# A change to a kernel

A Trainium2 kernel in Tile. Each change is traced through the code before it is run; then its result is given, and at the end why.

## The inputs

From the reference program:

~~~python
D_MODEL = 2048
BATCH = 1
SEQ = 512
DEPTH = 1
N_MIXERS = 3
PLE_DIM = 256
D_FF = 4 * D_MODEL
CHUNK = 64
EPS = 1e-6
GLA_HEADS = 4
GLA_DK = D_MODEL // 2 // GLA_HEADS
GLA_DV = D_MODEL // GLA_HEADS
GLA_GATE_RANK = 16
GLA_GATE_NORM = 16.0
HGRN_EXPAND = 128
HGRN_HEADS = D_MODEL // HGRN_EXPAND
HGRN_DK = HGRN_EXPAND
HGRN_DV = D_MODEL // HGRN_HEADS
SSM_EXPAND = 2
SSM_DINNER = SSM_EXPAND * D_MODEL
SSM_HEADDIM = 64
SSM_HEADS = SSM_DINNER // SSM_HEADDIM
SSM_GROUPS = 8
SSM_STATE = 128
SSM_CONV = 4
SSM_CONV_DIM = SSM_DINNER + 2 * SSM_GROUPS * SSM_STATE
N_GLA = len(range(0, DEPTH, N_MIXERS))
N_HGRN = len(range(1, DEPTH, N_MIXERS))
N_SSM = len(range(2, DEPTH, N_MIXERS))
kernel_name = 'hybrid_gla_hgrn2_mamba2_trunk'
~~~

The reference program's inputs, by name, type and shape:

~~~text
x: float32 [1, 512, 2048]
p: float32 [1, 1, 512, 256]
norm_mix: float32 [1, 2048]
norm_mlp: float32 [1, 2048]
norm_ple: float32 [1, 2048]
norm_final: float32 [2048]
w_up: float32 [1, 2048, 8192]
w_down: float32 [1, 8192, 2048]
w_ple_proj: float32 [1, 256, 2048]
w_ple_gate: float32 [1, 2048, 2048]
gla_w_in: float32 [1, 2048, 6160]
gla_w_gk2: float32 [1, 16, 1024]
gla_b_gk: float32 [1, 1024]
gla_gn: float32 [1, 512]
gla_w_out: float32 [1, 2048, 2048]
hgrn_lb_logits: float32 [1, 2048]
hgrn_w_in: float32 [0, 2048, 8192]
hgrn_gn: float32 [0, 128]
hgrn_w_out: float32 [0, 2048, 2048]
ssm_w_in: float32 [0, 2048, 10304]
ssm_conv_w: float32 [0, 4, 6144]
ssm_conv_b: float32 [0, 6144]
ssm_dt_bias: float32 [0, 64]
ssm_a_log: float32 [0, 64]
ssm_d: float32 [0, 64]
ssm_norm: float32 [0, 4096]
ssm_w_out: float32 [0, 4096, 2048]
~~~

## The kernel

This version passes the check below. Parts that the changes do not touch are left out, as marked.

~~~python
from contextlib import ExitStack
import numpy as np
import concourse.bass as bass
import concourse.tile as tile
from concourse import mybir
from concourse._compat import with_exitstack
F32 = mybir.dt.float32
F32R = mybir.dt.float32r
U8 = mybir.dt.uint8
I32 = mybir.dt.int32
AF = mybir.ActivationFunctionType
ALU = mybir.AluOpType
P = 128
T = 512
D = 2048
DFF = 8192
NK = D // P
NTT = T // P
H = 4
DK = 256
DV = 512
RANK = 16
PLE = 256
EPS = 1e-6
QUARTERS = (16, 4, 1)
REGIONS = ((0, 96), (96, 160), (160, 192))
NKP = NK // 2
HT = T // 2
NG = DFF // 256
SLICES = (3, 3, 3, 3, 4)
PLAIN = (0, 3, 7)
_INS = [
    "x", "p", "norm_mix", "norm_mlp", "norm_ple", "norm_final", "w_up", "w_down",
    "w_ple_proj", "w_ple_gate", "gla_w_in", "gla_w_gk2", "gla_b_gk", "gla_gn", "gla_w_out",
]
def shape_constants():
    ident = np.eye(P, dtype=np.float32)
    restart = np.ones((P, T), np.float32)
    restart[:, ::P] = 0.0
    s = np.arange(P)[:, None]
    masks = []
    for h in QUARTERS:
        m = np.zeros((P, 2, 192), np.float32)
        for i, (a, b) in enumerate(REGIONS):
            blk = np.arange(b - a) // ((3 - i) * h)
            m[:, :, a:b] = ((s // (4 * h) == blk) & (s % (4 * h) // h == i))[:, None, :]
        masks.append(m.reshape(P, -1))
    masks.append(np.tile(np.eye(P, dtype=np.float32), (1, NTT)))
    return ident, restart, np.ascontiguousarray(np.concatenate(masks, axis=1))
@with_exitstack
def trunk_kernel(ctx, tc, a, out):
    nc = tc.nc
    const = ctx.enter_context(tc.tile_pool(name="const", bufs=1))
    wpool = ctx.enter_context(tc.tile_pool(name="wpool", bufs=1))
    spool = ctx.enter_context(tc.tile_pool(name="spool", bufs=34))
    small = ctx.enter_context(tc.tile_pool(name="small", bufs=8))
    scope = ExitStack()
    acon = scope.enter_context(tc.tile_pool(name="acon", bufs=1))
    apool = scope.enter_context(tc.tile_pool(name="apool", bufs=2))
    mm = ctx.enter_context(tc.tile_pool(name="mm", bufs=6, space=bass.MemoryType.PSUM))
    at = ctx.enter_context(tc.tile_pool(name="at", bufs=2, space=bass.MemoryType.PSUM))
    dram = ctx.enter_context(tc.tile_pool(name="dram", bufs=1, space=bass.MemoryType.DRAM))
    def slot(shape, name, dtype=F32):
        return spool.tile(shape, dtype, tag="s", name=name)
    def tiny(shape, name):
        return small.tile(shape, F32, tag="tiny", name=name)
    def bank(name):
        return mm.tile([P, 512], F32, tag="mm", name=name)
    def abank(name):
        return at.tile([P, 512], F32, tag="at", name=name)
    ident = const.tile([P, P], F32, name="ident")
    nc.sync.dma_start(ident, a["c_ident"])
    ones = const.tile([P, P], F32, name="ones")
    nc.vector.memset(ones, 1.0)
    VOFF = {}
    vcols = const.tile([P, 64], F32, name="vcols")
    off = 0
    for n in ("norm_mix", "norm_mlp", "norm_ple", "gla_b_gk", "gla_gn"):
        VOFF[n] = off
        off += a[n].shape[1] // P
    vrows = [const.tile([n, P], F32, name=f"vrows{b}") for b, n in enumerate((16, off - 16))]
    for n in VOFF:
        k = a[n].shape[1] // P
        eng, dst = (nc.scalar, vrows[0]) if n == "norm_mix" else (nc.gpsimd, vrows[1][VOFF[n] - 16:VOFF[n] - 16 + k, :])
        eng.dma_start(dst, a[n].rearrange("o (k p) -> (o k) p", p=P))
    def vec_columns(b):
        n, o = ((16, 0), (off - 16, 16))[b]
        ps = bank(f"ps_vec{b}")
        nc.tensor.transpose(out=ps[:, :n], in_=vrows[b], identity=ident[:n, :n])
        nc.vector.tensor_copy(vcols[:, o:o + n], ps[:, :n])
    def vec(n, k):
        return vcols[:, VOFF[n] + k:VOFF[n] + k + 1]
    restart = acon.tile([P, T], F32, name="restart")
    masks = acon.tile([P, 384 * len(QUARTERS) + T], U8, name="masks")
    att_diag = acon.tile([P, T], F32, name="att_diag")
    warm = bank("ps_warm")
    for _ in range(9):
        nc.tensor.matmul(warm[:, :P], lhsT=ones, rhs=ones, start=True, stop=True)
    xT_d = dram.tile([NK, P, T], F32, name="xT_d")
    gated_d = dram.tile([NK, P, T], F32, name="gated_d")
    h_d = dram.tile([NKP, P, 2, T], F32, name="h_d")
    z_d = dram.tile([NG, P, 2, T], F32, name="z_d")
    wpool.tile([P, 2048], F32, tag="raw", name="raw_size", bufs=3)
    def wtile(shape, tag, name, dtype=F32):
        return wpool.tile(shape, dtype, tag=tag, name=name, bufs={"raw": 3, "whi": 4, "wlo": 4, "ld": 2}[tag])
    def load_w(src, shape, name):
        raw = wtile(shape, "raw", f"raw_{name}")
        nc.sync.dma_start(raw, src)
        hi = wtile(shape, "whi", f"whi_{name}", F32R)
        nc.scalar.copy(hi, raw)
        lo = wtile(shape, "wlo", f"wlo_{name}", F32R)
        nc.vector.tensor_tensor(out=lo, in0=raw, in1=hi.bitcast(F32), op=ALU.subtract)
        return hi, lo
    def w_rows(w, k0, nk, c0, nc_):
        return w[k0 * P:(k0 + nk) * P, c0:c0 + nc_].rearrange("(k p) c -> p k c", p=P)
    def mm3(ps, wa, wb, first, last):
        nc.tensor.matmul(ps, lhsT=wa[0], rhs=wb[0], start=first, stop=False)
        nc.tensor.matmul(ps, lhsT=wa[0], rhs=wb[1], start=False, stop=False)
        nc.tensor.matmul(ps, lhsT=wa[1], rhs=wb[0], start=False, stop=last)
    def hl(t):
        return t[:, 0, :], t[:, 1, :]
    def step(bg):
        if bg is not None:
            next(bg, None)
    def proj_a(w, k0, xs, c0, ncols, evac, bg=None, name="pa"):
        n = len(xs)
        for g in range(ncols // 256):
            pss = [bank(f"ps_{name}{g}_{i}") for i in range(2)]
            for k4 in range(n // 4):
                hi, lo = load_w(w_rows(w, k0 + 4 * k4, 4, c0 + 256 * g, 256), [P, 4, 256], f"{name}{g}_{k4}")
                for kk in range(4):
                    k = 4 * k4 + kk
                    for i in range(2):
                        s = slice(i * P, (i + 1) * P)
                        mm3(pss[i], (hi[:, kk, s], lo[:, kk, s]), hl(xs[k]), k == 0, k == n - 1)
                step(bg)
            for i in range(2):
                evac(2 * g + i, pss[i])
    def proj_b(w, xs, c0, evac, bg=None, name="pb"):
        n = len(xs)
        pss = [bank(f"ps_{name}_{t}") for t in range(NTT)]
        for k2 in range(n // 2):
            hi, lo = load_w(w_rows(w, 2 * k2, 2, c0, 512), [P, 2, 512], f"{name}_{k2}")
            for kk in range(2):
                k = 2 * k2 + kk
                for t in range(NTT):
                    s = slice(t * P, (t + 1) * P)
                    xh, xl = hl(xs[k])
                    mm3(pss[t], (xh[:, s], xl[:, s]), (hi[:, kk, :], lo[:, kk, :]), k == 0, k == n - 1)
            step(bg)
        for t in range(NTT):
            evac(t, pss[t])
    def rstd_of(ssum, n, w, name):
        ms = tiny([P, w], f"ms_{name}")
        nc.vector.tensor_scalar(out=ms, in0=ssum, scalar1=1.0 / n, scalar2=EPS, op0=ALU.mult, op1=ALU.add)
        hb = small.tile([P, w], I32, tag="tiny", name=f"hb_{name}")
        nc.vector.tensor_single_scalar(hb, ms.bitcast(I32), 1, op=ALU.arith_shift_right)
        y = tiny([P, w], f"y0_{name}")
        nc.vector.tensor_scalar(
            out=y.bitcast(I32), in0=hb, scalar1=-1.0, scalar2=float(0x5F3759DF), op0=ALU.mult, op1=ALU.add)
        for i in range(3):
            u = tiny([P, w], f"u{i}_{name}")
            nc.vector.tensor_tensor(out=u, in0=y, in1=y, op=ALU.mult)
            nc.vector.scalar_tensor_tensor(out=u, in0=ms, scalar=-0.5, in1=u, op0=ALU.mult, op1=ALU.mult)
            y2 = tiny([P, w], f"y{i + 1}_{name}")
            nc.vector.scalar_tensor_tensor(out=y2, in0=u, scalar=1.5, in1=y, op0=ALU.add, op1=ALU.mult)
            y = y2
        return y
    def token_sums(sq, name):
        ps = abank(f"ps_ts_{name}")
        for t in range(NTT):
            nc.tensor.matmul(ps[:, t:t + 1], lhsT=sq[:, t * P:(t + 1) * P], rhs=ones[:, :1], start=True, stop=True)
        return ps[:, :NTT]
    def bcast(r, dst, name):
        dg = slot([P, NTT, P], f"dg_{name}")
        nc.vector.tensor_tensor(
            out=dg, in0=ident.unsqueeze(1).broadcast_to([P, NTT, P]),
            in1=r.unsqueeze(2).broadcast_to([P, NTT, P]), op=ALU.mult)
        ps = abank(f"ps_bc_{name}")
        nc.tensor.matmul(ps, lhsT=ones, rhs=dg.rearrange("p a b -> p (a b)"), start=True, stop=True)
        nc.scalar.copy(dst, ps)
    x2 = a["x"].rearrange("o t d -> (o t) d")
    w_in = a["gla_w_in"].rearrange("o k c -> (o k) c")
    rb = const.tile([P, T], F32, name="rb")
    rtok = const.tile([P, NTT], F32, name="rtok")
    rinv = const.tile([P, NTT], F32, name="rinv")
    ssq = const.tile([P, 8, NTT], F32, name="ssq")
    X = [None] * NK
    def load(shape, name):
        return wtile(shape, "ld", name)
    xc = [None] * (NK // 2)
    def x_load(cc):
        xc[cc] = slot([P, NTT, 256], f"x_{cc}")
        nc.sync.dma_start(xc[cc], x2[:, cc * 256:(cc + 1) * 256].rearrange("(j p) c -> p j c", p=P))
    def x_tile(k):
        ps = abank(f"ps_xT{k}")
        for j in range(NTT):
            nc.tensor.transpose(
                out=ps[:, j * P:(j + 1) * P], in_=xc[k // 2][:, j, (k % 2) * P:(k % 2 + 1) * P], identity=ident)
        if k == 0:
            vec_columns(0)
# ... lines 202 to 206 left out
        X[k] = xt
        raw = slot([P, T], f"xr_{k}")
        nc.vector.tensor_copy(raw, ps)
        nc.gpsimd.dma_start(xT_d[k], raw)
    def x_squares(cc):
        junk = slot([P, NTT, 256], f"xsq_{cc}")
        for j in range(NTT):
            nc.scalar.activation(
                out=junk[:, j, :], in_=xc[cc][:, j, :], func=AF.Square, accum_out=ssq[:, cc, j:j + 1])
# ... lines 216 to 220 left out
    def evac_q(h):
        q[h] = slot([P, 2, T], f"q_{h}")
        def f(i, ps):
            nc.vector.scalar_tensor_tensor(
                out=q[h][:, i, :], in0=ps, scalar=DK ** -0.5, in1=rb, op0=ALU.mult, op1=ALU.mult)
        return f
    def evac_k(h):
        k_[h] = slot([P, 2, T], f"k_{h}")
        def f(i, ps):
            nc.vector.tensor_tensor(out=k_[h][:, i, :], in0=ps, in1=rb, op=ALU.mult)
        return f
    ps_lr = bank("ps_lr")
    pss = [bank(f"ps_qk0_{i}") for i in range(4)]
    wqk = [None] * (NK // 4)
    def qk_weights(k4):
        wqk[k4] = [
            load_w(w_rows(w_in, 4 * k4, 4, 1024 * b, 256), [P, 4, 256], f"qk0_{b}_{k4}") for b in range(2)]
    def low_rank(k):
        wt = ws[k // 8][:, k % 8, :]
        if k:
            nc.tensor.matmul(ps_lr[:96, :], lhsT=wt[:, :96], rhs=X[k][:, 1, :], start=False, stop=False)
        nc.tensor.matmul(ps_lr, lhsT=wt, rhs=X[k][:, 0, :], start=k == 0, stop=k == NK - 1)
        if not k:
            nc.tensor.matmul(ps_lr[:96, :], lhsT=wt[:, :96], rhs=X[k][:, 1, :], start=False, stop=False)
    x_load(0)
    x_tile(0)
# ... lines 247 to 251 left out
    for k in range(NK):
        if k % 4 == 1 and k < NK - 3:
            qk_weights(k // 4 + 1)
        for i in range(4):
            hi, lo = wqk[k // 4][i // 2]
            s = slice((i % 2) * P, (i % 2 + 1) * P)
            mm3(pss[i], (hi[:, k % 4, s], lo[:, k % 4, s]), hl(X[k]), k == 0, k == NK - 1)
        if k == 0:
            vec_columns(1)
# ... lines 261 to 263 left out
            for b in range(2):
# ... lines 265 to 268 left out
                for o in (0, 32, 64):
                    nc.scalar.copy(t[:, :, o:o + RANK], src)
                nc.vector.tensor_tensor(out=t[:, :, 96:96 + RANK], in0=src, in1=t[:, :, 0:RANK].bitcast(F32), op=ALU.subtract)
                ws.append(t)
        if k > 1:
            low_rank(k - 2)
        for _ in range(2):
            if ready < NK:
                if ready % 2 == 0 and ready // 2 + 1 < NK // 2:
                    x_load(ready // 2 + 1)
                x_tile(ready)
# ... lines 280 to 282 left out
        if k == 2:
            w2_raw = slot([P, 1024], "w2_raw")
            nc.gpsimd.memset(w2_raw, 0.0)
            for b in (0, 32, 64, 96):
                nc.gpsimd.dma_start(w2_raw[b:b + RANK, :], a["gla_w_gk2"].rearrange("o r c -> (o r) c"))
            W2 = slot([P, 1024], "W2", F32R)
            nc.scalar.copy(W2, w2_raw)
            nc.vector.tensor_tensor(out=W2[64:96, :], in0=w2_raw[64:96, :], in1=W2[64:96, :].bitcast(F32), op=ALU.subtract)
            nc.gpsimd.dma_start(restart, a["c_restart"])
            nc.gpsimd.memset(att_diag, 0.0)
            nm = a["c_masks"].shape[1]
            for o in range(0, nm, 1024):
                w = min(1024, nm - o)
                mf = slot([P, w], f"mask_f{o}")
                nc.gpsimd.dma_start(mf, a["c_masks"][:, o:o + w])
                nc.gpsimd.tensor_copy(masks[:, o:o + w], mf)
        if k == NK - 4:
            ssum = tiny([P, NTT], "ssum_x")
# ... lines 301 to 311 left out
    L = slot([P, T], "L", F32R)
    nc.scalar.copy(L, lrs)
    nc.vector.tensor_tensor(out=L[32:64, :], in0=lrs[32:64, :], in1=L[32:64, :].bitcast(F32), op=ALU.subtract)
    for i in range(2):
        fq(i, pss[i])
    for i in range(2):
        fk(i, pss[2 + i])
    def decay(h):
        yield
        av = slot([P, 2, T], f"za_{h}")
        mn = slot([P, 2, T], f"zm_{h}")
        for d in range(2):
            f = 2 * h + d
            ps = bank(f"ps_z{h}_{d}")
            nc.tensor.matmul(ps, lhsT=W2[:, f * P:(f + 1) * P], rhs=L, start=True, stop=True)
            nc.scalar.activation(out=av[:, d, :], in_=ps, func=AF.Abs, bias=vec("gla_b_gk", f))
            nc.vector.tensor_scalar(
# ... lines 329 to 339 left out
    AH = [None] * 3
    def scores(h):
# ... lines 342 to 354 left out
        yield
        ps = abank(f"ps_l64_{h}")
        for j in range(NTT):
            for d in range(2):
                nc.tensor.matmul(
                    ps[:64, j * 64:(j + 1) * 64], lhsT=e2[:, 0, d * NTT + j], rhs=e2[:, 1, d * NTT + j],
                    start=d == 0, stop=d == 1)
        def put64():
            nc.vector.tensor_copy(
                att_diag.rearrange("p (j t) -> p j t", t=P)[:64, :, 64:],
                ps[:64, :256].rearrange("p (j t) -> p j t", t=64))
        def make(n):
# ... lines 367 to 378 left out
            qt = apool.tile([P, 2, NTT, 192], F32, tag="qt", name=f"qt_{h}_{n}")
            def region(i):
                a, b = REGIONS[i]
                return qt.rearrange("p d j x -> p (d j) x")[:, :, a:b].rearrange(
                    "p g (b f t) -> p g b f t", f=3 - i, t=n)
            def later(x, i):
                return x.rearrange("p d (g b f t) -> p (d g) b f t", g=NTT, f=4, t=n)[:, :, :, i + 1:, :]
# ... lines 386 to 393 left out
        def use(n, kt, qt):
            pss = [abank(f"ps_l{n}_{h}_{b}") for b in range(2)]
            for j in range(NTT):
                for d in range(2):
                    nc.tensor.matmul(
                        pss[j // 2][:, (j % 2) * 192:(j % 2 + 1) * 192], lhsT=kt[:, d, j * P:(j + 1) * P],
                        rhs=qt[:, d, j, :], start=d == 0, stop=d == 1)
            return pss
        def put(n, pss):
            m0 = 384 * QUARTERS.index(n)
            for b in range(2):
                for i, (x, y) in enumerate(REGIONS):
                    def cut(t):
                        return t.rearrange("p (g x) -> p g x", g=2)[:, :, x:y].rearrange(
                            "p g (b f t) -> p g b f t", f=3 - i, t=n)
                    nc.vector.copy_predicated(
                        out=att_diag[:, b * 256:(b + 1) * 256].rearrange(
                            "p (g b f t) -> p g b f t", g=2, f=4, t=n)[:, :, :, i + 1:, :],
                        mask=cut(masks[:, m0:m0 + 384]), data=cut(pss[b][:, :384]))
        made = make(QUARTERS[0])
        yield
        put64()
        yield
        for x, n in enumerate(QUARTERS):
            pss = use(n, *made)
            yield
            put(n, pss)
            if x < 2:
                made = make(QUARTERS[x + 1])
# ... lines 423 to 426 left out
        yield
        psd = abank(f"ps_diag_{h}")
        nc.tensor.matmul(psd, lhsT=ones, rhs=pr[:, 0, :], start=True, stop=True)
        eq = slot([P, 2, T], f"eq_{h}")
# ... lines 431 to 445 left out
        def off(dst, sj, t0, nt):
            for d in range(2):
                nc.tensor.matmul(
                    dst, lhsT=ek[:, d, sj * P:(sj + 1) * P], rhs=eq[:, d, t0 * P:(t0 + nt) * P],
                    start=d == 0, stop=d == 1)
# ... lines 451 to 464 left out
        for j, srcs in parts:
            AH[j] = slot([P, 2, T - j * P], f"AH_{h}_{j}", F32R)
            for s, o in srcs:
                w = s.shape[1]
                nc.scalar.copy(AH[j][:, 0, o:o + w], s)
                nc.vector.tensor_tensor(
                    out=AH[j][:, 1, o:o + w], in0=s, in1=AH[j][:, 0, o:o + w].bitcast(F32), op=ALU.subtract)
        yield
    G = [None] * H
    def evac_v(h):
        v[h] = [None] * NTT
        def f(t, ps):
            r = rtok[:, t:t + 1]
            if t == NTT - 1:
                vt = slot([P, DV], f"v_{h}_{t}")
                nc.scalar.activation(out=vt, in_=ps, func=AF.Copy, scale=r)
            else:
                vt = slot([P, 2, DV], f"v_{h}_{t}", F32R)
                nc.scalar.activation(out=vt[:, 0, :], in_=ps, func=AF.Copy, scale=r)
                nc.vector.scalar_tensor_tensor(
                    out=vt[:, 1, :], in0=ps, scalar=r, in1=vt[:, 0, :].bitcast(F32), op0=ALU.mult, op1=ALU.subtract)
            v[h][t] = vt
# ... lines 487 to 489 left out
        def f(i, ps):
            g = G[h][i // 2]
            nc.vector.tensor_tensor(out=g[:, i % 2, :], in0=ps, in1=rb, op=ALU.mult)
            if i % 2:
                sg = slot([P, 2, T], f"sg_{h}_{i // 2}")
                nc.scalar.activation(out=sg, in_=g, func=AF.Sigmoid)
                for b in range(2):
                    nc.vector.scalar_tensor_tensor(
                        out=g[:, b, :], in0=sg[:, b, :], scalar=vec("gla_gn", i - 1 + b), in1=g[:, b, :],
                        op0=ALU.mult, op1=ALU.mult)
        return f
    GH = [None] * NK
    def load_gated(i):
        raw = slot([P, T], f"gr_{i}")
        nc.gpsimd.dma_start(raw, gated_d[i])
        split_gated(i, raw)
    def split_gated(i, src):
        t = slot([P, 2, T], f"GH_{i}", F32R)
        nc.scalar.copy(t[:, 0, :], src)
        nc.vector.tensor_tensor(out=t[:, 1, :], in0=src, in1=t[:, 0, :].bitcast(F32), op=ALU.subtract)
        GH[i] = t
    def outputs(h):
        acc = slot([P, T], f"oacc_{h}")
        ys = [slot([P, 2, T], f"y_{h}_{b}") for b in range(2)]
        for i in range(4):
            ps = bank(f"ps_o{h}_{i}")
            s = slice(i * P, (i + 1) * P)
            for j in range(3):
                mm3(ps[:, j * P:], (v[h][j][:, 0, s], v[h][j][:, 1, s]), hl(AH[j]), j == 0, False)
            nc.tensor.matmul(ps[:, 3 * P:], lhsT=v[h][3][:, s], rhs=att_diag[:, 3 * P:], start=False, stop=True)
            if i == 0:
                nc.scalar.activation(out=acc, in_=ps, func=AF.Square)
            else:
                sq = slot([P, T], f"osq_{h}_{i}")
                nc.scalar.activation(out=sq, in_=ps, func=AF.Square)
# ... lines 525 to 532 left out
        for i in range(4):
            y = ys[i // 2][:, i % 2, :]
            nc.vector.tensor_tensor(out=y, in0=y, in1=ro, op=ALU.mult)
            if h < H - 1:
                nc.gpsimd.dma_start(gated_d[4 * h + i], y)
            else:
                split_gated(4 * h + i, y)
        yield
    def chain(*gens):
        for g in gens:
            if g is not None:
                yield from g
    def drain(g):
        for _ in g:
            pass
    for h in range(H):
        if h:
# ... lines 550 to 553 left out
            bg = scores(h)
        else:
            bg = chain(decay(h), scores(h))
        proj_b(w_in, X, 2048 + 512 * h, evac_v(h), bg, f"v{h}")
# ... lines 558 to 565 left out
    mpool = ctx.enter_context(tc.tile_pool(name="mpool", bufs=1))
    def spare_tile(shape, name):
        return mpool.tile(shape, F32, tag="d", name=name)
    def temp(name):
        return spare_tile([P, T], name)
    def wide(name):
        return mpool.tile([P, 8, HT], F32, tag="w", name=name)
    acc2 = mpool.tile([P, T], F32, tag="acc2", name="acc2")
    def add_squares(src, name, first):
        if first:
            nc.scalar.activation(out=acc2, in_=src, func=AF.Square)
        else:
            sq = temp(f"sq_{name}")
            nc.scalar.activation(out=sq, in_=src, func=AF.Square)
            nc.vector.tensor_tensor(out=acc2, in0=acc2, in1=sq, op=ALU.add)
    S3, S1, R2, R4, A11, A12, A22 = range(7)
    spare = {}
    def operand_slots(kp, name):
        sums_ = [slot([P, 4, HT], f"{name}S{p}_{kp}", F32R) for p in range(2)]
        if kp % 2 == 0:
            b_ = [slot([P, 4, HT], f"{name}A{p}_{kp}", F32R) for p in range(2)]
            spare[name] = b_
            runs = [[(0, 3, b_[p][:, 0:3, :])] for p in range(2)]
        else:
            e = slot([P, 4, HT], f"{name}A_{kp}", F32R)
            b_ = spare[name]
# ... lines 592 to 597 left out
    def operands(kp, u, d, name):
# ... lines 599 to 602 left out
        nc.vector.tensor_tensor(out=d[:, 3, :], in0=ub[:, 2, :], in1=d[:, 2, :], op=ALU.subtract)
        nc.scalar.copy(sums_[0], d)
        nc.vector.tensor_tensor(out=sums_[1], in0=d, in1=sums_[0].bitcast(F32), op=ALU.subtract)
        for (o, n, hi), (_, _, lo) in zip(*runs):
            for first, m, blk in ((0, 1, 0), (1, 1, 2), (2, 1, 3)) if n < 3 else ((0, 1, 0), (1, 2, 2)):
                if not o <= first < o + n:
                    continue
                src = ub[:, blk:blk + m, :]
                f = first - o
                nc.scalar.copy(hi[:, f:f + m, :], src)
                nc.vector.tensor_tensor(
                    out=lo[:, f:f + m, :], in0=src, in1=hi[:, f:f + m, :].bitcast(F32), op=ALU.subtract)
        return ops
    late = {}
    XOPS = [None] * NKP
    def evac_out(i, ps):
        kp = i // 2
        if i % 2 == 0:
            late["x"] = load([P, 2, T], f"xres_{kp}")
            nc.gpsimd.dma_start(late["x"], xT_d[i:i + 2].rearrange("k p t -> p k t"))
            if kp == 5:
                late["s"] = wtile([P, 2, 2, T], "raw", "u_late")
            if kp in (5, 6):
                late["u"] = late["s"][:, kp - 5, :, :]
            else:
                late["w"] = wide(f"u_{kp}")
                late["u"] = late["w"][:, 0:4, :].rearrange("p (a h) t -> p a (h t)", a=2)
# ... lines 630 to 635 left out
        if i % 2:
            nc.gpsimd.dma_start(h_d[kp], late["x"])
            if kp < 5:
                XOPS[kp] = operands(kp, late["u"], late["w"][:, 4:8, :], "X")
# ... lines 640 to 643 left out
    f2 = mpool.tile([P, T], F32, tag="f2", name="f2")
    g2 = mpool.tile([P, T], F32, tag="g2", name="g2")
    def rest_of_scale():
        ssum = token_sums(acc2, "mlp")
        ms = tiny([P, NTT], "ms2")
        nc.vector.tensor_scalar(out=ms, in0=ssum, scalar1=1.0 / D, scalar2=EPS, op0=ALU.mult, op1=ALU.add)
        r = rstd_of(ssum, D, NTT, "mlp")
        f = tiny([P, NTT], "f")
        nc.vector.tensor_tensor(out=f, in0=r, in1=rinv, op=ALU.mult)
        ft = tiny([P, NTT], "ft")
        nc.vector.tensor_tensor(out=ft, in0=f, in1=f, op=ALU.mult)
        bcast(ft, f2, "f2")
        gi_ = tiny([P, NTT], "gi")
        nc.vector.tensor_tensor(out=gi_, in0=ms, in1=r, op=ALU.mult)
        nc.vector.tensor_tensor(out=gi_, in0=gi_, in1=rtok, op=ALU.mult)
        gt = tiny([P, NTT], "gt")
        nc.vector.tensor_tensor(out=gt, in0=gi_, in1=gi_, op=ALU.mult)
        bcast(gt, g2, "g2")
# ... lines 662 to 664 left out
    PRODUCTS = ((A11, B11), (R2, T2), (S3, T3), (S1, T1), (A12, B21), (R4, B22), (A22, T4))
    BANK = ((0, 0), (0, 1), (1, 0), (1, 1), (2, 0), (2, 1), (3, 0))
    def group_banks(g, name):
        out_ = []
        for b in range(4):
            pool, tag = (at, "at") if g % 2 and b > 1 else (mm, "mm")
            out_.append(pool.tile([P, 2, HT], F32, tag=tag, name=f"ps_{name}_{b}"))
        return out_
    def chunk_sums(w, k4, g, name):
        raw = wtile([P, 2, 8, P], "raw", f"raw_{name}")
        rows = raw.rearrange("p q (k b n) c -> p (q k) b (n c)", k=2, b=2)
        nc.sync.dma_start(rows[:, :, 0, :], w_rows(w, 4 * k4, 4, 256 * g, 256))
        tc.keep_in_program_order(nc.vector.tensor_tensor(
            out=raw[:, :, 2:4, :], in0=raw[:, :, 1:5:3, :], in1=raw[:, :, 0:1, :].broadcast_to([P, 2, 2, P]),
            op=ALU.add))
        nc.vector.tensor_tensor(out=raw[:, :, 6, :], in0=raw[:, :, 2, :], in1=raw[:, :, 4, :], op=ALU.add)
        nc.vector.tensor_tensor(out=raw[:, :, 7, :], in0=raw[:, :, 6, :], in1=raw[:, :, 5, :], op=ALU.add)
        return raw
    def chunk(ps, raw, k4, xops, first, last, name):
        for q_ in range(2):
            hi = wtile([P, 8, P], "whi", f"whi_{name}_{q_}", F32R)
            nc.scalar.copy(hi[:, 1:8, :], raw[:, q_, 1:8, :])
            lo = wtile([P, 8, P], "wlo", f"wlo_{name}_{q_}", F32R)
            nc.vector.tensor_tensor(
                out=lo[:, 1:8, :], in0=raw[:, q_, 1:8, :], in1=hi[:, 1:8, :].bitcast(F32), op=ALU.subtract)
            for n, (xa, wb) in enumerate(PRODUCTS):
                b, half = BANK[n]
                xh, xl = xops[2 * k4 + q_][xa]
                dst = ps[b][:, half, :]
                nc.tensor.matmul(
                    dst, lhsT=hi[:, wb, :], rhs=xh, start=first and q_ == 0 and half == 0, stop=False)
                nc.tensor.matmul(dst, lhsT=hi[:, wb, :], rhs=xl, start=False, stop=False)
                nc.tensor.matmul(
                    dst, lhsT=lo[:, wb, :], rhs=xh, start=False, stop=last and q_ == 1 and (b == 3 or half == 1))
    def combine(ps, name):
        e = wide(f"e_{name}")
        nc.scalar.copy(e[:, 4, :], ps[0][:, 0, :])
        nc.vector.tensor_tensor(out=e[:, 7, :], in0=ps[0][:, 1, :], in1=e[:, 4, :], op=ALU.subtract)
        nc.vector.tensor_tensor(out=e[:, 6, :], in0=e[:, 7, :], in1=ps[1][:, 0, :], op=ALU.subtract)
        nc.vector.tensor_tensor(
            out=e[:, 3:6:2, :], in0=ps[1][:, 1:2, :].broadcast_to([P, 2, HT]), in1=e[:, 6:8, :], op=ALU.add)
        nc.vector.tensor_tensor(out=e[:, 0:3:2, :], in0=ps[2], in1=e[:, 4:6, :], op=ALU.add)
        nc.vector.tensor_tensor(out=e[:, 1, :], in0=ps[3][:, 0, :], in1=e[:, 6, :], op=ALU.subtract)
        return e[:, 0:4, :].rearrange("p (f h) t -> p f (h t)", f=2)
    def hidden(g, ps):
        z = combine(ps, f"up{g}")
        nc.scalar.activation(out=z, in_=z, func=AF.Relu)
        nc.scalar.activation(out=z, in_=z, func=AF.Square)
        for f in range(2):
            nc.gpsimd.dma_start(z_d[g, :, f, :], z[:, 1 - f, :])
    def residual_in(s_, g):
        hs = load([P, 2, T], f"h_{s_}_{g}")
        nc.gpsimd.dma_start(hs, h_d[g])
        if s_ == 0:
            nc.vector.tensor_tensor(out=hs, in0=hs, in1=g2.unsqueeze(1).broadcast_to([P, 2, T]), op=ALU.mult)
        return hs
    def residual_out(s_, g, hs):
        if s_ == len(SLICES) - 1:
            nc.vector.tensor_tensor(out=hs, in0=hs, in1=f2.unsqueeze(1).broadcast_to([P, 2, T]), op=ALU.mult)
        nc.gpsimd.dma_start(h_d[g], hs)
    def add_slice(s_, g, ps):
        z = combine(ps, f"dn{s_}_{g}")
        hs = residual_in(s_, g)
        for f in range(2):
            nc.vector.tensor_tensor(out=hs[:, f, :], in0=hs[:, f, :], in1=z[:, 1 - f, :], op=ALU.add)
        residual_out(s_, g, hs)
    ZOPS = [None] * NG
    ZH = [None] * (2 * NG)
    def hidden_operands(kp, u, d):
        ub = u.rearrange("p k (h t) -> p (k h) t", h=2)
        uh, ul, dh, dl = (slot([P, 4, HT], f"Z{n}_{kp}", F32R) for n in ("h", "l", "dh", "dl"))
        nc.scalar.copy(uh, ub)
        nc.vector.tensor_tensor(out=d[:, 0:2, :], in0=ub[:, 0:2, :], in1=ub[:, 1:4:2, :], op=ALU.subtract)
        nc.vector.tensor_tensor(out=d[:, 2, :], in0=ub[:, 0, :], in1=d[:, 1, :], op=ALU.subtract)
        nc.vector.tensor_tensor(out=d[:, 3, :], in0=ub[:, 2, :], in1=d[:, 2, :], op=ALU.subtract)
        nc.scalar.copy(dh, d)
        nc.vector.tensor_tensor(out=ul, in0=ub, in1=uh.bitcast(F32), op=ALU.subtract)
        nc.vector.tensor_tensor(out=dl, in0=d, in1=dh.bitcast(F32), op=ALU.subtract)
        ZOPS[kp] = [(dh[:, o, :], dl[:, o, :]) for o in range(4)] + [(uh[:, o, :], ul[:, o, :]) for o in (0, 2, 3)]
        for k in range(2):
            ZH[2 * kp + k] = [t[:, 2 * k:2 * k + 2, :].rearrange("p h t -> p (h t)") for t in (uh, ul)]
    def plain_chunk(ps, k4, g, first, last, name):
        hi, lo = load_w(w_rows(w_dn, 4 * k4, 4, 256 * g, 256), [P, 4, 256], name)
        for kk in range(4):
            for i in range(2):
                s = slice(i * P, (i + 1) * P)
                mm3(ps[i], (hi[:, kk, s], lo[:, kk, s]), ZH[4 * k4 + kk], first and kk == 0, last and kk == 3)
    def add_plain(s_, g, ps):
        hs = residual_in(s_, g)
        for i in range(2):
            nc.vector.tensor_tensor(out=hs[:, i, :], in0=hs[:, i, :], in1=ps[i], op=ALU.add)
        residual_out(s_, g, hs)
    built = [0]
    def build(kc):
        for kp in (2 * kc, 2 * kc + 1):
            u = load([P, 2, T], f"z_{kp}")
            nc.gpsimd.dma_start(u, z_d[kp])
            d = spare_tile([P, 4, HT], f"zd_{kp}")
            hidden_operands(kp, u, d)
    def build_to(n):
        while built[0] < min(n, NG // 2):
            build(built[0])
            built[0] += 1
    todo = []
    def flush():
        while todo:
            todo.pop(0)()
    work = []
    for g in range(NG):
        for k4 in range(NK // 4):
            work.append((0, g, k4, k4 == 0, k4 == NK // 4 - 1))
    c0 = 0
    for s_, nc_ in enumerate(SLICES):
        for g in range(NKP):
            for j in range(nc_):
                work.append((1 + s_, g, c0 + j, j == 0, j == nc_ - 1))
        c0 += nc_
    def raw_of(n):
        if n >= len(work):
            return None
        stage, g, k4, _, _ = work[n]
        if stage == 0:
            return chunk_sums(w_up, k4, g, f"up{g}_{k4}")
        if g not in PLAIN:
            return chunk_sums(w_dn, k4, g, f"dn{g}_{k4}")
    raw_next = raw_of(0)
    ps = None
    for n, (stage, g, k4, first, last) in enumerate(work):
        raw, raw_next = raw_next, raw_of(n + 1)
        s_ = stage - 1
        if stage == 0:
            name = f"up{g}"
            if first:
                ps = group_banks(g, name)
            chunk(ps, raw, k4, XOPS, first, last, f"{name}_{k4}")
            if g == 0 and k4 == 2:
                rest_of_scale()
        else:
            end = sum(SLICES[:stage])
            if g == 0:
                build_to(k4 + 1)
            name = f"d{s_}_{g}"
            if g in PLAIN:
                if first:
                    ps = [bank(f"ps_{name}_{i}") for i in range(2)]
                plain_chunk(ps, k4, g, first, last, f"{name}_{k4}")
            else:
                if first:
                    ps = group_banks(g not in (1, 5), name)
                chunk(ps, raw, k4, ZOPS, first, last, f"{name}_{k4}")
            if g == 2 and last:
                build_to(end + 1)
        if todo and not first:
            flush()
        if last:
            if stage == 0:
                todo.append(lambda g=g, ps=ps: hidden(g, ps))
            else:
                todo.append(lambda s_=s_, g=g, ps=ps: (add_plain if g in PLAIN else add_slice)(s_, g, ps))
    flush()
    turn = [0]
    def temp(name):
        turn[0] += 1
        return spare_tile([P, T], name) if turn[0] % 2 else mpool.tile([P, T], F32, tag="w", name=name)
    U = [None] * NK
    h1 = [None] * NKP
    r3 = const.tile([P, NTT], F32, name="r3")
    acc2 = mpool.tile([P, T], F32, tag="acc2", name="acc3")
    def h_of(i):
        return h1[i // 2][:, i % 2, :]
    def residual(kp):
        h1[kp] = slot([P, 2, T], f"hf_{kp}")
        nc.gpsimd.dma_start(h1[kp], h_d[kp])
        for i in (2 * kp, 2 * kp + 1):
            t = slot([P, 2, T], f"U_{i}", F32R)
            nc.scalar.activation(out=t[:, 0, :], in_=h_of(i), func=AF.Copy, scale=vec("norm_ple", i))
            nc.vector.scalar_tensor_tensor(
                out=t[:, 1, :], in0=h_of(i), scalar=vec("norm_ple", i), in1=t[:, 0, :].bitcast(F32),
                op0=ALU.mult, op1=ALU.subtract)
            U[i] = t
            if i == 0:
                nc.scalar.activation(out=acc2, in_=h_of(i), func=AF.Square)
            else:
                sq = temp(f"sq_ple_{i}")
                nc.scalar.activation(out=sq, in_=h_of(i), func=AF.Square)
                nc.vector.tensor_tensor(out=acc2, in0=acc2, in1=sq, op=ALU.add)
    p_raw = slot([P, NTT, PLE], "p_raw")
    nc.gpsimd.dma_start(p_raw, a["p"].rearrange("l o (j p) c -> p (l o j) c", p=P))
    PT = []
    for k in range(PLE // P):
        ps = abank(f"ps_pT{k}")
        for j in range(NTT):
            nc.tensor.transpose(out=ps[:, j * P:(j + 1) * P], in_=p_raw[:, j, k * P:(k + 1) * P], identity=ident)
        t = slot([P, 2, T], f"PT_{k}", F32R)
        nc.scalar.copy(t[:, 0, :], ps)
        nc.vector.tensor_tensor(out=t[:, 1, :], in0=ps, in1=t[:, 0, :].bitcast(F32), op=ALU.subtract)
        PT.append(t)
    nf = [slot([P, 1024], f"nf_{b}") for b in range(2)]
    for b in range(2):
        nc.gpsimd.dma_start(
            nf[b], a["norm_final"][b * 1024:(b + 1) * 1024].rearrange("(o d) -> o d", o=1).broadcast_to([P, 1024]))
    w_pp = a["w_ple_proj"].rearrange("o k c -> (o k) c")
    w_pg = a["w_ple_gate"].rearrange("o k c -> (o k) c")
    hn = [[slot([P, 1024], f"hn_{t}_{b}") for b in range(2)] for t in range(NTT)]
    ssf = const.tile([P, NTT, 5], F32, name="ssf")
    GROUPS = ((0, 512), (512, 512), (1024, 512), (1536, 256), (1792, 256))
    def embed_weights(c0, w, gi):
        raw = load([P, 2, w], f"raw_wp{gi}")
        nc.sync.dma_start(raw, w_rows(w_pp, 0, 2, c0, w))
        hi = slot([P, 2, w], f"wph{gi}", F32R)
        nc.scalar.copy(hi, raw)
        lo = slot([P, 2, w], f"wpl{gi}", F32R)
        nc.vector.tensor_tensor(out=lo, in0=raw, in1=hi.bitcast(F32), op=ALU.subtract)
        return hi, lo
    def embed(t, gi, wp):
        c0, w = GROUPS[gi]
        ts_ = slice(t * P, (t + 1) * P)
        pp = abank(f"ps_ple{t}_{gi}")
        ph = abank(f"ps_h{t}_{gi}") if w == 512 else pp[:, w:]
        for k in range(2):
            mm3(pp[:, :w], (PT[k][:, 0, ts_], PT[k][:, 1, ts_]), (wp[0][:, k, :], wp[1][:, k, :]), k == 0, k == 1)
        for j in range(w // P):
            nc.tensor.transpose(out=ph[:, j * P:(j + 1) * P], in_=h_of(c0 // P + j)[:, ts_], identity=ident)
        return pp[:, :w], ph[:, :w]
    def finish(t, gi, psg, pp, ph):
        c0, w = GROUPS[gi]
        sg = temp(f"gate{t}_{gi}")
        nc.scalar.activation(out=sg[:, :w], in_=psg[:, :w], func=AF.Sigmoid, scale=r3[:, t:t + 1])
        nc.vector.tensor_tensor(out=sg[:, :w], in0=sg[:, :w], in1=pp, op=ALU.mult)
        d = hn[t][c0 // 1024][:, c0 % 1024:c0 % 1024 + w]
        nc.vector.tensor_tensor(out=d, in0=sg[:, :w], in1=ph, op=ALU.add)
        nc.scalar.activation(out=sg[:, :w], in_=d, func=AF.Square, accum_out=ssf[:, t, gi:gi + 1])
        nc.vector.tensor_tensor(out=d, in0=d, in1=nf[c0 // 1024][:, c0 % 1024:c0 % 1024 + w], op=ALU.mult)
    for gi, (c0, w) in enumerate(GROUPS):
        nk = 1024 // w
        wp = embed_weights(c0, w, gi)
        if gi < len(GROUPS) - 1:
            pss = [bank(f"ps_g{gi}_{t}") for t in range(NTT)]
            for kb in range(NK // nk):
                if gi == 0:
                    residual(kb)
                hi, lo = load_w(w_rows(w_pg, nk * kb, nk, c0, w), [P, nk, w], f"wg{gi}_{kb}")
                for kk in range(nk):
                    k = nk * kb + kk
                    for t in range(NTT):
                        s = slice(t * P, (t + 1) * P)
                        mm3(pss[t][:, :w], (U[k][:, 0, s], U[k][:, 1, s]), (hi[:, kk, :], lo[:, kk, :]),
                            k == 0, k == NK - 1)
            if gi == 0:
                nc.vector.tensor_copy(r3, rstd_of(token_sums(acc2, "ple"), D, NTT, "ple"))
            for t in range(NTT):
                finish(t, gi, pss[t], *embed(t, gi, wp))
        else:
            wl = [load_w(w_rows(w_pg, nk * kb, nk, c0, w), [P, nk, w], f"wg{gi}_{kb}") for kb in range(NK // nk)]
            for t in range(NTT):
                s = slice(t * P, (t + 1) * P)
                pp, ph = embed(t, gi, wp)
                ps = bank(f"ps_g{gi}_{t}")
                for k in range(NK):
                    hi, lo = wl[k // nk]
                    mm3(ps[:, :w], (U[k][:, 0, s], U[k][:, 1, s]), (hi[:, k % nk, :], lo[:, k % nk, :]),
                        k == 0, k == NK - 1)
                finish(t, gi, ps, pp, ph)
                ssum = tiny([P, 1], f"ssf_{t}")
                nc.vector.tensor_reduce(out=ssum, in_=ssf[:, t:t + 1, :], axis=mybir.AxisListType.X, op=ALU.add)
                r = rstd_of(ssum, D, 1, f"f{t}")
                for b in range(4):
                    d = hn[t][b // 2][:, (b % 2) * 512:(b % 2 + 1) * 512]
                    if b % 2:
                        nc.scalar.activation(out=d, in_=d, func=AF.Copy, scale=r)
                    else:
                        nc.vector.tensor_scalar_mul(d, d, r)
                    nc.sync.dma_start(out[t * P:(t + 1) * P, b * 512:(b + 1) * 512], d)
def kernel(**inputs):
    import concourse.bacc as _bacc
    import concourse.tile as _tile
    from concourse.bass_utils import run_bass_kernel_spmd as _run
    nc = _bacc.Bacc("TRN2", target_bir_lowering=False, num_devices=1, dynamic_dma_scratch_size=1024)
    arrays, aps = {}, {}
    def give(name, arr):
        arr = np.ascontiguousarray(arr)
        arrays[f"in_{name}"] = arr
        aps[name] = nc.dram_tensor(
            f"in_{name}", arr.shape, mybir.dt.from_np(arr.dtype), kind="ExternalInput").ap()
    for name in _INS:
        give(name, inputs[name])
    for name, arr in zip(("c_ident", "c_restart", "c_masks"), shape_constants()):
        give(name, arr)
    out = nc.dram_tensor("out_0", (T, D), F32, kind="ExternalOutput").ap()
    with _tile.TileContext(nc) as tc:
        trunk_kernel(tc, aps, out)
    r = _run(nc, [arrays], core_ids=[0])
    return r.results[0]["out_0"].reshape(1, T, D)
~~~

## The check

Each version is built for the chip and then run in the instruction-level simulator with its race detector on. The run must end, and the outputs must be finite and agree with the reference within bounds. A version can fail by a data race, a semaphore race, a deadlock, NaN or inf, wrong values, a read of memory that it has not written, or a refusal by the build. The simulator fills memory that was never written with NaN and refuses most reads of bytes that still belong to an earlier tile. Tile gives a tile its slot at its first write; tiles of one tag take their slots in the order in which the code first writes them, while other ready work may be reordered; a deadlock over slots is found when the kernel is built. The race detector takes semaphore waits and drains, with what follows from them, as order. Queue order serves between TensorE's matmuls and transposes, except in the row-tile case below; on another engine it does not order a compute instruction's write after an earlier compute instruction's read, whatever the distance. It also counts as data races, when nothing orders them, two engines on one PSUM bank and 32-partition quadrant, reads included; two matmuls from different row tiles of one tiling mode into one bank and quadrant; and two Pool instructions in which different Q7 cores both read or both write the same 16 partitions, the cores being counted from each operand's start partition. A wait on an engine's compute instruction covers its earlier compute instructions. Most reads of SBUF or PSUM bytes last written under another tensor's name are refused, padding included.

## Change 1, to the kernel above

~~~diff
--- before.py
+++ after.py
@@ -27,7 +27,7 @@
 NKP = NK // 2
 HT = T // 2
 NG = DFF // 256
-SLICES = (3, 3, 3, 3, 4)
+SLICES = (4, 3, 3, 3, 3)
 PLAIN = (0, 3, 7)
 _INS = [
     "x", "p", "norm_mix", "norm_mlp", "norm_ple", "norm_final", "w_up", "w_down",
@@ -100,6 +100,7 @@
     gated_d = dram.tile([NK, P, T], F32, name="gated_d")
     h_d = dram.tile([NKP, P, 2, T], F32, name="h_d")
     z_d = dram.tile([NG, P, 2, T], F32, name="z_d")
+    pp_d = dram.tile([NTT, P, D], F32, name="pp_d")
     wpool.tile([P, 2048], F32, tag="raw", name="raw_size", bufs=3)
     def wtile(shape, tag, name, dtype=F32):
         return wpool.tile(shape, dtype, tag=tag, name=name, bufs={"raw": 3, "whi": 4, "wlo": 4, "ld": 2}[tag])
@@ -769,6 +770,32 @@
     def flush():
         while todo:
             todo.pop(0)()
+    w_pp = a["w_ple_proj"].rearrange("o k c -> (o k) c")
+    PT = []
+    def embedding():
+        p_raw = slot([P, NTT, PLE], "p_raw")
+        nc.gpsimd.dma_start(p_raw, a["p"].rearrange("l o (j p) c -> p (l o j) c", p=P))
+        for k in range(PLE // P):
+            ps = bank(f"ps_pT{k}")
+            for j in range(NTT):
+                nc.tensor.transpose(
+                    out=ps[:, j * P:(j + 1) * P], in_=p_raw[:, j, k * P:(k + 1) * P], identity=ident)
+            t = slot([P, 2, T], f"PT_{k}", F32R)
+            nc.scalar.copy(t[:, 0, :], ps)
+            nc.vector.tensor_tensor(out=t[:, 1, :], in0=ps, in1=t[:, 0, :].bitcast(F32), op=ALU.subtract)
+            PT.append(t)
+    def project_embedding(gi):
+        hi, lo = load_w(w_rows(w_pp, 0, 2, 512 * gi, 512), [P, 2, 512], f"wp{gi}")
+        for t2 in range(NTT // 2):
+            o = load([P, 2, 512], f"pp_{gi}_{t2}")
+            for t in range(2):
+                ts_ = slice((2 * t2 + t) * P, (2 * t2 + t + 1) * P)
+                ps = bank(f"ps_ple{gi}_{t2}_{t}")
+                for k in range(2):
+                    mm3(ps, (PT[k][:, 0, ts_], PT[k][:, 1, ts_]), (hi[:, k, :], lo[:, k, :]), k == 0, k == 1)
+                nc.scalar.copy(o[:, t, :], ps)
+            nc.gpsimd.dma_start(
+                pp_d[2 * t2:2 * t2 + 2, :, 512 * gi:512 * gi + 512].rearrange("t p c -> p t c"), o)
     work = []
     for g in range(NG):
         for k4 in range(NK // 4):
@@ -799,8 +826,14 @@
             chunk(ps, raw, k4, XOPS, first, last, f"{name}_{k4}")
             if g == 0 and k4 == 2:
                 rest_of_scale()
+            if g == NG - 1 and k4 == 0:
+                embedding()
         else:
             end = sum(SLICES[:stage])
+            if s_ == 0 and g == 0 and first:
+                for i in range(4):
+                    build_to(i // 2 + 1)
+                    project_embedding(i)
             if g == 0:
                 build_to(k4 + 1)
             name = f"d{s_}_{g}"
@@ -812,7 +845,7 @@
                 if first:
                     ps = group_banks(g not in (1, 5), name)
                 chunk(ps, raw, k4, ZOPS, first, last, f"{name}_{k4}")
-            if g == 2 and last:
+            if g == 2 and last and 8 * (SLICES[s_] + 1) <= 34:
                 build_to(end + 1)
         if todo and not first:
             flush()
@@ -848,44 +881,23 @@
                 sq = temp(f"sq_ple_{i}")
                 nc.scalar.activation(out=sq, in_=h_of(i), func=AF.Square)
                 nc.vector.tensor_tensor(out=acc2, in0=acc2, in1=sq, op=ALU.add)
-    p_raw = slot([P, NTT, PLE], "p_raw")
-    nc.gpsimd.dma_start(p_raw, a["p"].rearrange("l o (j p) c -> p (l o j) c", p=P))
-    PT = []
-    for k in range(PLE // P):
-        ps = abank(f"ps_pT{k}")
-        for j in range(NTT):
-            nc.tensor.transpose(out=ps[:, j * P:(j + 1) * P], in_=p_raw[:, j, k * P:(k + 1) * P], identity=ident)
-        t = slot([P, 2, T], f"PT_{k}", F32R)
-        nc.scalar.copy(t[:, 0, :], ps)
-        nc.vector.tensor_tensor(out=t[:, 1, :], in0=ps, in1=t[:, 0, :].bitcast(F32), op=ALU.subtract)
-        PT.append(t)
     nf = [slot([P, 1024], f"nf_{b}") for b in range(2)]
     for b in range(2):
         nc.gpsimd.dma_start(
             nf[b], a["norm_final"][b * 1024:(b + 1) * 1024].rearrange("(o d) -> o d", o=1).broadcast_to([P, 1024]))
-    w_pp = a["w_ple_proj"].rearrange("o k c -> (o k) c")
     w_pg = a["w_ple_gate"].rearrange("o k c -> (o k) c")
     hn = [[slot([P, 1024], f"hn_{t}_{b}") for b in range(2)] for t in range(NTT)]
     ssf = const.tile([P, NTT, 5], F32, name="ssf")
     GROUPS = ((0, 512), (512, 512), (1024, 512), (1536, 256), (1792, 256))
-    def embed_weights(c0, w, gi):
-        raw = load([P, 2, w], f"raw_wp{gi}")
-        nc.sync.dma_start(raw, w_rows(w_pp, 0, 2, c0, w))
-        hi = slot([P, 2, w], f"wph{gi}", F32R)
-        nc.scalar.copy(hi, raw)
-        lo = slot([P, 2, w], f"wpl{gi}", F32R)
-        nc.vector.tensor_tensor(out=lo, in0=raw, in1=hi.bitcast(F32), op=ALU.subtract)
-        return hi, lo
-    def embed(t, gi, wp):
+    def embed(t, gi):
         c0, w = GROUPS[gi]
         ts_ = slice(t * P, (t + 1) * P)
-        pp = abank(f"ps_ple{t}_{gi}")
-        ph = abank(f"ps_h{t}_{gi}") if w == 512 else pp[:, w:]
-        for k in range(2):
-            mm3(pp[:, :w], (PT[k][:, 0, ts_], PT[k][:, 1, ts_]), (wp[0][:, k, :], wp[1][:, k, :]), k == 0, k == 1)
+        pp = load([P, w], f"ppr{t}_{gi}")
+        tc.keep_in_program_order(nc.gpsimd.dma_start(pp, pp_d[t, :, c0:c0 + w]))
+        ph = abank(f"ps_h{t}_{gi}")
         for j in range(w // P):
             nc.tensor.transpose(out=ph[:, j * P:(j + 1) * P], in_=h_of(c0 // P + j)[:, ts_], identity=ident)
-        return pp[:, :w], ph[:, :w]
+        return pp, ph[:, :w]
     def finish(t, gi, psg, pp, ph):
         c0, w = GROUPS[gi]
         sg = temp(f"gate{t}_{gi}")
@@ -897,7 +909,6 @@
         nc.vector.tensor_tensor(out=d, in0=d, in1=nf[c0 // 1024][:, c0 % 1024:c0 % 1024 + w], op=ALU.mult)
     for gi, (c0, w) in enumerate(GROUPS):
         nk = 1024 // w
-        wp = embed_weights(c0, w, gi)
         if gi < len(GROUPS) - 1:
             pss = [bank(f"ps_g{gi}_{t}") for t in range(NTT)]
             for kb in range(NK // nk):
@@ -913,12 +924,12 @@
             if gi == 0:
                 nc.vector.tensor_copy(r3, rstd_of(token_sums(acc2, "ple"), D, NTT, "ple"))
             for t in range(NTT):
-                finish(t, gi, pss[t], *embed(t, gi, wp))
+                finish(t, gi, pss[t], *embed(t, gi))
         else:
             wl = [load_w(w_rows(w_pg, nk * kb, nk, c0, w), [P, nk, w], f"wg{gi}_{kb}") for kb in range(NK // nk)]
             for t in range(NTT):
                 s = slice(t * P, (t + 1) * P)
-                pp, ph = embed(t, gi, wp)
+                pp, ph = embed(t, gi)
                 ps = bank(f"ps_g{gi}_{t}")
                 for k in range(NK):
                     hi, lo = wl[k // nk]
~~~

### Trace

1. Hunks in order.
- `SLICES = (4, 3, 3, 3, 3)`: the four-chunk slice moves from last to first. Touches tag "s" occupancy and chunk indices.
- `pp_d`: a DRAM tile [4, 128, 2048].
- `embedding` and `project_embedding`: the transposed `p` and its projection move into the MLP. Tags "s", "mm", "raw", "whi", "wlo", "ld".
- Call of `embedding()` at `g == NG - 1 and k4 == 0`; calls of `project_embedding(i)` at the first item of slice 0, mixed with `build_to`.
- Guard `8 * (SLICES[s_] + 1) <= 34` on the early build.
- End section: old `PT`, `embed_weights` and projection removed; `embed` loads `pp` from `pp_d` into "ld" and always takes an "at" bank for `ph`.

2. Slices. The sum is 4+3+3+3+3 = 16 = NG/2. `c0` runs 0, 4, 7, 10, 13, so the last slice covers chunks 13..15. `end` is 4, 7, 10, 13, 16. `residual_in` scales by `g2` at `s_ == 0`, and `residual_out` by `f2` at `len(SLICES) - 1` = 4; both still follow the slice index. Every chunk is added once per g.

3. Are "s" slots enough in slice 0? Each `hidden_operands` takes 4 slots, so 8 per chunk. Four chunks take 32; with `PT_0` and `PT_1` this is 34 of 34, and the PT readers (`project_embedding`) precede `build_to(3)` in code anyway. At g == 2 the guard gives 8·5 = 40 > 34, so no early build. In slice 1, g == 0, `build_to(5)` wants 8 slots with at least 2 free; the rest come from ZOPS whose last readers are slice 0's g == 7 matmuls, all earlier in the code. In slices 1 to 3 the guard gives 32 <= 34, so the early build fits. In slice 4 `build_to(17)` is clipped to 16, already built by then. No slot waits on later code.

4. "s" during the up phase. `operand_slots` gives 2 sums plus 2 for an even kp, 2 sums plus 1 for an odd kp: 7 per pair, 28 over NKP = 8 (its left-out lines fill views, and are not guessed at). `p_raw`, `PT_0`, `PT_1` make 31. `p_raw` is [P,4,256], 4 KiB, the size of a [P,2,T] slot. This fits.

5. PSUM at the call of `embedding()`. Item n = 124 is g = 31, k4 = 0. `group_banks(30)` took four "mm" banks, and its `hidden(30)` is still in `todo`, because `if todo and not first` flushes only at n = 125. `group_banks(31)` took two "mm" and two "at". All six "mm" are therefore held when the code reaches `ps = bank(f"ps_pT{k}")`. Is this a deadlock? `ps_pT0` waits for the release of a g = 30 bank, whose readers are in `combine(ps, "up30")`, later in the code.

6. Following it: those readers are scalar copies and vector operations on `ps[0..3]`, writing `e` of tag "w". The former holder of "w" is `hidden(29)`'s tile, flushed at n = 121, with its DMAs issued. Nothing in `combine(30)` reads `p_raw`, `PT` or `ps_pT`. Between the call and the flush no other tile of tag "mm" is first written, so the order within the tag does not place anything needed behind `ps_pT0`. The chunk of n = 125 uses "whi", "wlo" and the banks already held by g = 31. The four transposes are merely not ready; other ready work may go ahead, `combine(30)` included. Slots alone make no cycle.

7. One more edge: `tc.keep_in_program_order(nc.vector.tensor_tensor(...))` in `chunk_sums`. At n = 125, `raw_of(126)` traces such an instruction after the vector subtract of `PT_0` and before `combine(30)`. If the call holds it behind earlier vector work only, it waits for the PT subtract, which waits for `combine(30)`, which is free to go ahead. If it also held later vector work behind it, there would be a cycle: PT subtract, `ps_pT0`, `combine(30)`, kept instruction, PT subtract. The printed lines do not give the second meaning; this stays a risk and not a finding.

8. Item n = 128 (slice 0, g 0, j 0). `hidden(31)` is pending with two "mm" and two "at". Sixteen `ps_ple` banks rotate through four "mm"; each is freed by `nc.scalar.copy(o[:, t, :], ps)`. Then g = 0, plain, takes two. `raw_of(128)` and `raw_of(129)` return None (g = 0 is in PLAIN), so no "raw" is held beside `load_w`. "ld" has two buffers: `z_0`, `z_1`, then `o`, each with readers that follow at once. `build(0)` and `build(1)` read `z_d[0..3]`, written at n well below 128. The Z slots wait for XOPS, whose last readers end at n = 127. No wait points forward.

9. Operand checks. `mm3` gets lhsT [128,128] and rhs [128,512] in F32R, output 512 fp32: one bank, as the Trainium skill's PSUM page allows. In the changed hunks GpSimd only issues DMAs on SBUF and DRAM, never on PSUM. `t` is read back by `PT.append(t)`, filled for k = 0 and 1 before any `project_embedding`.

10. `pp_d` indices. The write `pp_d[2*t2:2*t2+2, :, 512*gi:512*gi+512].rearrange("t p c -> p t c")` matches `o` [P,2,512]. Over gi 0..3 and t2 0..1 it fills all four blocks by 2048 columns. Reads `pp_d[t, :, c0:c0+w]` use columns up to 1792+256 = 2048; every byte was written under this tile's name, and Tile orders the load behind the store. The Trainium skill says on its DMA page that a dependent DMA must wait for the first one's completion semaphore; Tile emits that wait for a pool's DRAM tile.

11. End section. "s" now holds 8 `h1` + 16 `U` + 2 `nf` + 4 `hn` = 30 in group 0; by group 2, four `h1` are free and four more `hn` come: 30. "ld": `pp` for t waits for `finish(t-2)`, earlier. The kept DMA sits behind the `h1` and `nf` loads, all earlier. "at": `ph` alone per t, freed by `finish`. `finish` reads `pp` from SBUF and `ph` from PSUM, one PSUM input per vector instruction. The last group used `pp[:, w:]`; now `ph[:, :w]` of its own bank, the right transposes j = 0, 1.

12. Removed blocks: `wp` and the old PT are no longer read anywhere; `w_pp` is defined before its only use.

13. Weighing. No certain fault was found. The riskiest new access is the first transpose into `ps_pT0` with all six "mm" banks held; it is closed by `combine` in `hidden(30)`, which depends on nothing of `embedding` and can go first. The remaining doubt is a build deadlock there through `keep_in_program_order`. The forecast is a pass.

Verdict before the run: it passes the check (chance of passing: 69 in 100).

### Result

The version passed the check.

## Why change 1 passed

A near version deadlocked:

~~~text
DeadlockException: Deadlock detected!
Tile h_0_2_14356 (needed by I-14357, InstDMACopy from kernel.py::718) is waiting for a slot of tag 'ld' of pool 'wpool' (bufs=2); all of that tag's slots are held by z_8_14259, z_9_14273.
[cut]
~~~

From that version to this one:

~~~diff
--- before.py
+++ after.py
@@ -846,5 +846,5 @@
                     ps = group_banks(g not in (1, 5), name)
                 chunk(ps, raw, k4, ZOPS, first, last, f"{name}_{k4}")
-            if g == 2 and last:
+            if g == 2 and last and 8 * (SLICES[s_] + 1) <= 34:
                 build_to(end + 1)
         if todo and not first:
~~~

The version holds because of `if g == 2 and last and 8 * (SLICES[s_] + 1) <= 34`. Each chunk costs 8 "s" slots, since `hidden_operands` takes 4 and `build` calls it twice. With `SLICES = (4, 3, 3, 3, 3)` the first slice keeps 32 of 34 slots until its g = 6 matmuls, the last readers of the `dh` and `dl` tiles; g = 7 is in `PLAIN` and reads only `uh` and `ul`. The guard evaluates 40 <= 34 there and skips the early build; the three-chunk slices give 32 and keep it.

The near version lacked the guard. After g = 2 of slice 0 it called `build_to(5)`, that is `build(4)`, whose tiles are `z_8` and `z_9`. These fill both "ld" buffers, as the message prints. Only 2 "s" slots remain for operands that need 8, so the readers of `z_8` and `z_9` wait for slots that g = 6 must release first.

`add_slice(0, 2, ...)`, flushed during g = 3, then needs `h_0_2` in "ld". The rest of the cycle is likely, from the code: the single "w" tile made by `combine` stays held until `hs` is added, later groups cannot empty their PSUM banks, and g = 6 is never reached.

The rule, that a tile waiting for a slot must not depend on later work that itself waits for that tile, comes from the code and the message. The kernel before the change ended its slices with the four-chunk one, where `build_to(end + 1)` was clipped.

On a chip. No chip run of this version is shown, and a pass in the simulator leaves that open.

The trace in hindsight. One detail of step 3 is false: it gives slice 0's g == 7 matmuls as the last readers of all of `ZOPS`, but g = 7 is plain and reads only `uh` and `ul` through `ZH`, so half of the slots, those of `dh` and `dl`, are last read at g = 6. All these readers are still earlier in the code than slice 1, so its conclusion stands. Step 3 decided it: "8·5 = 40 > 34, so no early build" describes the guard whose absence deadlocked the near version. It counted only tag "s"; the message shows that the block surfaces in "ld", where `z_8` and `z_9` shut out `h_0_2`, a link the trace did not draw. Step 13 therefore named a lesser risk as the riskiest. The result settles step 7's doubt: `keep_in_program_order` makes no cycle around `ps_pT0`, and all six held "mm" banks do no harm. Step 7 rested on a guess about that call's meaning, and step 4 partly on left-out lines of `operand_slots`.

To carry over. When slice lengths are reordered under a prefetch, recount the slots at the prefetch point for every slice, and check whether the prefetch's staging tiles share a tag with tiles that the current slice must still load.
